# A change to a kernel

A Trainium2 kernel in raw Bass for eight cores. Each change is traced through the code before it is run; then its result is given, and at the end why.

## The inputs

From the reference program:

~~~python
D_MODEL = 1024
BATCH = 1
SEQ = 1024
DEPTH = 1
HEAD_DIM = 64
N_Q_HEADS = 8
N_KV_HEADS = 2
Q_PER_KV = N_Q_HEADS // N_KV_HEADS
ATTN_WIDTH = N_Q_HEADS * HEAD_DIM
KV_WIDTH = N_KV_HEADS * HEAD_DIM
WINDOW = 128
BLOCK = 128
ROPE_THETA = 500000.0
ROT_DIM = HEAD_DIM // 4
POOL_WINDOWS = (2, 4, 8, 16)
N_POOL_GROUPS = len(POOL_WINDOWS)
POOL_WIDTH = D_MODEL - ATTN_WIDTH
POOL_GROUP_WIDTH = POOL_WIDTH // N_POOL_GROUPS
MIX_WIDTH = ATTN_WIDTH + POOL_WIDTH
IN_PROJ_WIDTH = ATTN_WIDTH + 2 * KV_WIDTH + POOL_WIDTH
D_FF = 2816
FFN_RESIDUAL_WEIGHT = 0.5
LN_EPS = 1e-5
DEEPNORM_ALPHA = (2.0 * DEPTH) ** 0.25
DEEPNORM_BETA = (8.0 * DEPTH) ** -0.25
N_SUBLAYERS = 3
ADA_WIDTH = 3 * N_SUBLAYERS * D_MODEL
NEG_INF = -1e30
kernel_name = "hymba_swa_sink_multiscale_pool_macaron_deepnorm_adaln"
_drawn_inputs = setup_inputs
def setup_inputs(seed: int = 0) -> dict:
    key = jax.random.key(seed)
    ks = jax.random.split(key, 24)
    L, D = DEPTH, D_MODEL
    def nrm(k, shape, scale):
        return jax.random.normal(k, shape, jnp.float32) * scale
    v_cols = jnp.ones((IN_PROJ_WIDTH,), jnp.float32).at[
        ATTN_WIDTH + KV_WIDTH:ATTN_WIDTH + 2 * KV_WIDTH].set(DEEPNORM_BETA)
    return {
        "x": nrm(ks[0], (BATCH, SEQ, D), 1.0),
        "c": nrm(ks[1], (BATCH, D), 1.0),
        "w_ada": nrm(ks[2], (L, D, ADA_WIDTH), 0.1 * D ** -0.5),
        "b_ada": nrm(ks[3], (L, ADA_WIDTH), 0.01),
        "ffn1_w1": nrm(ks[4], (L, D, D_FF), D ** -0.5),
        "ffn1_w3": nrm(ks[5], (L, D, D_FF), D ** -0.5),
        "ffn1_w2": nrm(ks[6], (L, D_FF, D), DEEPNORM_BETA * D_FF ** -0.5),
        "ln1_g": 1.0 + nrm(ks[7], (L, D), 0.05),
        "ln1_b": nrm(ks[8], (L, D), 0.05),
        "w_in": nrm(ks[9], (L, D, IN_PROJ_WIDTH), D ** -0.5) * v_cols,
        "b_in": nrm(ks[10], (L, IN_PROJ_WIDTH), 0.01),
        "attn_sinks": nrm(ks[11], (L, N_Q_HEADS), 0.5),
        "w_pool": nrm(ks[12], (L, N_POOL_GROUPS, POOL_GROUP_WIDTH, POOL_GROUP_WIDTH), POOL_GROUP_WIDTH ** -0.5),
        "pool_scale": 1.0 + nrm(ks[13], (L, POOL_WIDTH), 0.1),
        "w_out": nrm(ks[14], (L, MIX_WIDTH, D), DEEPNORM_BETA * MIX_WIDTH ** -0.5),
        "b_out": nrm(ks[15], (L, D), 0.01),
        "ln2_g": 1.0 + nrm(ks[16], (L, D), 0.05),
        "ln2_b": nrm(ks[17], (L, D), 0.05),
        "ffn2_w1": nrm(ks[18], (L, D, D_FF), D ** -0.5),
        "ffn2_w3": nrm(ks[19], (L, D, D_FF), D ** -0.5),
        "ffn2_w2": nrm(ks[20], (L, D_FF, D), DEEPNORM_BETA * D_FF ** -0.5),
        "ln3_g": 1.0 + nrm(ks[21], (L, D), 0.05),
        "ln3_b": nrm(ks[22], (L, D), 0.05),
    }
def setup_inputs(seed=0):
    import zlib
    import numpy as np
    out = dict(_drawn_inputs(seed))
    spreads = {}
    factors = {'b_ada': 8.0, 'b_in': 21.408, 'attn_sinks': 30.059, 'b_out': 7.036}
    for name, (base, spread) in spreads.items():
        noise = np.random.default_rng([zlib.crc32(name.encode()), seed]).standard_normal(out[name].shape)
        drawn = base * np.exp(spread * noise) if base else spread * noise
        out[name] = __import__('jax').numpy.asarray(drawn.astype(out[name].dtype))
    for name, factor in factors.items():
        out[name] = (out[name] * factor).astype(out[name].dtype)
    return out
~~~

## The kernel

This version passes the check below. Parts that the changes do not touch are left out, as marked.

~~~python
import concourse.bass as bass
from concourse import mybir
from contextlib import ExitStack
NCORES = 8
P = 128
D = 1024
S = 1024
KC = D // P
H = 512
FF = 2816
BLOCKS = FF // (2 * P)
HEAD = 64
# ... lines 13 to 18 left out
PREV, OWN = 0, 1
ZA, ZB, ZC = BLOCKS, BLOCKS + 1, BLOCKS + 2
G0 = BLOCKS + 3
PANELS = G0 + BLOCKS
Z_COLS = {ZA: (0, 512), ZB: (512, 512), ZC: (1024, 256)}
Z_K, Z_V, Z_Q = 0, 128, 512
Z_POOL = (256, 384, 1024, 1152)
Z_PREV_W = 768
# ... lines 27 to 63 stand in the diff
PLACE = {what: n for n, what in enumerate(STREAM)}
QUARTERED = 6
V_BADA, V_G1, V_B1, V_G2, V_B2, V_BOUT, V_PS = 0, 72, 80, 88, 96, 104, 112
NV = 116
T_ID, T_OWN, T_OWN_T, T_PREV_T, T_ROPE, T_FLAG, T_NEG = 0, 128, 256, 384, 512, 576, 577
NT = 578
U1, U2P, U2O, U3 = 0, 8, 12, 16
def above(eng, sem, n):
    if n > 0:
        eng.wait_ge(sem, n)
def layer(nc, t, o_out):
# ... lines 75 to 77 left out
    def at(name, shape, dtype, offset=None):
# ... lines 79 to 84 left out
        return nc.alloc_sbuf_tensor_at(name, shape, dtype, offset=offset)
# ... lines 86 to 91 left out
    u_hi = at("u_hi", [P, 2, KC, P], f32r)
    u_lo = at("u_lo", [P, 2, KC, P], f32r)
    h = [at(f"h{i}", [P, D], f32) for i in range(2)]
    tmp = at("tmp", [P, D], f32)
# ... lines 96 to 100 left out
    gated = at("gated", [P, 2, 2 * P], f32)
    gt_hi = [at(f"gt_hi{i}", [P, 2, P], f32r) for i in range(2)]
    gt_lo = [at(f"gt_lo{i}", [P, 2, P], f32r) for i in range(2)]
    tables = at("tables", [P, NT], f32)
    vec = at("vec", [P, NV], f32)
    ones = at("ones", [P, P], f32)
    mods = at("mods", [P, 9 * KC], f32)
    coef = at("coef", [P, 3, 2, KC], f32)
# ... lines 109 to 135 left out
    ident = tables[:, T_ID:T_ID + P]
    z = (z_prev, z_own)
    ctx = ExitStack()
    with ctx:
        ps = ctx.enter_context(nc.psum_tensor("ps", [P, 8, H], f32))
        def sem(name):
            return ctx.enter_context(nc.semaphore(name))
        raw_in = [[sem(f"raw_in{s}_{q}") for q in range(GROUPS)] for s in range(RAW)]
        w2_in = [sem(f"w2_in{s}") for s in range(2)]
        vec_in, c_in, tables_in, x_in, sinks_in, mix_in = (sem(n) for n in ("vec_in", "c_in", "tables_in", "x_in", "sinks_in", "mix_in"))
        ones_ok, c_ok, warm_ok, c_spread = sem("ones_ok"), sem("c_ok"), sem("warm_ok"), sem("c_spread")
        high_ok, low_ok = sem("high_ok"), sem("low_ok")
        w2h_ok, w2l_ok = sem("w2h_ok"), sem("w2l_ok")
        ada_sum, mod_ok, coef_ok = sem("ada_sum"), sem("mod_ok"), sem("coef_ok")
        spread_done, gate_ok = sem("spread_done"), sem("gate_ok")
        x_t, u32_ok, uh_ok, u_ready = sem("x_t"), sem("u32_ok"), sem("uh_ok"), sem("u_ready")
        up_done, silu_ok, g_ok, t_done, gh_ok, gl_ok, down_done = (sem(n) for n in (
            "up_done", "silu_ok", "g_ok", "t_done", "gh_ok", "gl_ok", "down_done"))
# ... lines 154 to 157 left out
        diff_done, diff_ok, pool_done, pooled_ok = (sem(n) for n in ("diff_done", "diff_ok", "pool_done", "pooled_ok"))
        sink_ok, sc_done, prev_ok, sel_ok, max_ok, neg_ok, sd_ok, exp_ok, den_ok, rec_ok, prob_ok = (sem(n) for n in (
            "sink_ok", "sc_done", "prev_ok", "sel_ok", "max_ok", "neg_ok", "sd_ok", "exp_ok", "den_ok", "rec_ok", "prob_ok"))
        pt_done, pt_ok, pv_done, attn_ok, turned_ok = (sem(n) for n in ("pt_done", "pt_ok", "pv_done", "attn_ok", "turned_ok"))
# ... lines 162 to 167 stand in the diff
        def part_of(cols, bank):
            return ps[:, bank, 0:cols.stop - cols.start]
        NORM_BANKS = ((0, 1), (6, 7), (6, 7), (6, 7))
        RES_BANKS = {1: (6, 7), 2: (0, 1)}
        def step(e):
            if e < E2:
                return 0, GATINGS[e][0], GATINGS[e][1], GATINGS[e][0]
            return 1, e - E2, OWN, G0 + e - E2
        def panel_used(w):
            if w < BLOCKS:
                return up_done, GATINGS.index((w, OWN)) + 1
            if w < G0:
                return z_done, {ZA: 2, ZB: 3, ZC: 5}[w]
            return up_done, E2 + w - G0 + 1
# ... lines 182 to 185 left out
        def w2_used(v):
            return down_through(GATINGS.index((v, OWN)) if v < BLOCKS else E2 + v - BLOCKS)
        def used(n):
            kind, x = STREAM[n]
            return {"w": panel_used(x), "wo": (part_done, PARTS_BEFORE[2] + 1 + 2 * x), "ada": (ada_sum, GROUPS * (x + 1))}[kind]
        def landed(eng, n, q):
            if n < QUARTERED:
                eng.wait_ge(raw_in[n % RAW][q], 16 * (n // RAW + 1))
            else:
                eng.wait_ge(raw_in[n % RAW][0], 16 * (n // RAW + 1))
        def width(w):
            return Z_COLS[w][1] if w in Z_COLS else H
# ... lines 198 to 211 stand in the diff
                dst = raw[n % RAW]
                if kind == "ada":
                    dst, src = piece[n % RAW], t["ada"][x]
                elif kind == "wo":
                    src = t["w_out"][x]
                elif x < BLOCKS:
                    src = t["up"][0, x]
                elif x < G0:
                    src = t["w_in"][:, :, Z_COLS[x][0]:Z_COLS[x][0] + Z_COLS[x][1]]
                    dst = dst[:, :, 0:width(x)]
# ... lines 222 to 229 stand in the diff
                    sp.dma_start(dst[:, :, :], src).then_inc(raw_in[n % RAW][0], 16)
            def load_w2(v):
                if v == BLOCKS:
                    sp.wait_ge(pv_done, 2)
                elif v >= 2 and v != BLOCKS + 1:
# ... lines 235 to 250 stand in the diff
            sp.wait_ge(stored, 32)
        @block.gpsimd
        def _(pool):
            pool.memset(ones[:, :], 1.0).then_inc(ones_ok, 1)
            pool.memset(half_pow, -0.5).then_inc(ones_ok, 1)
            def rows(dst, name, landed):
                pool.dma_start(dst, t[name].broadcast_to([P, t[name].shape[1]])).then_inc(landed, 16)
            pool.wait_ge(ada_sum, EARLY * GROUPS)
            rows(sinks[:, 0:NH], "sinks", sinks_in)
# ... lines 260 to 264 left out
            rows(b_in[:, :], "b_in", mix_in)
# ... lines 266 to 270 left out
            rows(g3_row, "ln3_g", last_in)
            rows(b3_row, "ln3_b", last_in)
            power(3)
        @block.tensor
        def _(pe):
            def panel_product(out, w, tile, k0, k1, base=None, per=2, first=False, last=KC - 1):
# ... lines 277 to 283 stand in the diff
                    pe.matmul(out, x_h, high[hs][:, k, 0:n], start=(k == 0), stop=False)
                    pe.matmul(out, x_h, low[ls][:, k, 0:n], start=False, stop=False)
# ... lines 286 to 296 stand in the diff
                    return mm
            def gated_transposes(e):
                pe.wait_ge(g_ok, e + 1)
                if e >= 2:
                    pe.wait_ge(gl_ok, e - 1)
# ... lines 302 to 308 stand in the diff
                v = BLOCKS * f + i
                s, last = v % 2, i == BLOCKS - 1
                pe.wait_ge(gl_ok, e + 1)
                pe.wait_ge(w2l_ok, 2 * v + 2)
                for cols, at_bank in PARTS[tile if f == 0 else 3]:
                    out = part_of(cols, at_bank)
                    for j in range(2):
                        pe.matmul(out, gt_hi[e % 2][:, j], w2_hi[s][:, j, cols], start=(i == 0 and j == 0), stop=False)
                        pe.matmul(out, gt_hi[e % 2][:, j], w2_lo[s][:, j, cols], start=False, stop=False)
                        mm = pe.matmul(out, gt_lo[e % 2][:, j], w2_hi[s][:, j, cols], start=False, stop=(last and j == 1))
                    if last:
                        mm.then_inc(part_done, 1)
                if not last:
                    mm.then_inc(down_done, 1)
            def spread(g, half, out):
                unit = GATES[g]
                pe.wait_ge(mod_ok, 2 * (pieces_of(unit) - 1 + half))
                for c in range(KC // 2):
                    k = unit * KC + KC // 2 * half + c
                    mm = pe.transpose(ps[:, out, c * P:(c + 1) * P], mods[:, k:k + 1].broadcast_to([P, P]), ident)
                mm.then_inc(spread_done, 1)
            def norm_transposes(l, tile):
                for k in range(KC):
                    if k % 4 == 0:
                        pe.wait_ge(n_ok, 2 * l + k // 4 + 1)
                    mm = pe.transpose(ps[:, NORM_BANKS[l][k // 4], k % 4 * P:(k % 4 + 1) * P], h[tile][:, k * P:(k + 1) * P], ident)
                    if k % 4 == 3:
                        mm.then_inc(nt_done, 1)
            def residual_transposes(l):
                for half in range(2):
                    pe.wait_ge(turned_ok, 8 * (l - 1) + 4 * half + 4)
                    for c in range(4):
                        mm = pe.transpose(ps[:, RES_BANKS[l][half], c * P:(c + 1) * P], turned[:, 4 * half + c], ident)
                    mm.then_inc(res_t, 1)
            pe.wait_ge(ones_ok, 2)
            pe.wait_ge(c_in, 16)
            for half in range(2):
                mm = pe.matmul(ps[:, TR + half], ones[0:1, :], c_one[:, half * H:(half + 1) * H], start=True, stop=True)
            mm.then_inc(c_spread, 1)
            pe.wait_ge(tables_in, 16)
            pe.wait_ge(x_in, 32)
            for k in range(KC):
                for tile in range(2):
                    n = k % 2 * 2 + tile
                    mm = pe.transpose(ps[:, k // 2, n * P:(n + 1) * P], h[tile][:, k * P:(k + 1) * P], ident)
# ... lines 354 to 373 stand in the diff
            down(E2 - 1)
            pe.wait_ge(g_ok, E2)
            def project(w, tile, out, k0=0, k1=KC, base=None):
                mm = panel_product(ps[:, out, 0:width(w)], w, tile, k0, k1, base, first=tile == PREV or w == ZB)
                if k1 == KC:
                    mm.then_inc(z_done, 1)
            project(ZA, PREV, 4, 0, 6, U2P)
            pe.wait_ge(gl_ok, E2)
            norm_transposes(1, OWN)
            project(ZA, PREV, 4, 6, KC, U2P)
            project(ZA, OWN, 0, base=U2O)
            project(ZB, OWN, 1, 0, 4)
            pe.wait_ge(rope_ok, 2)
            for tile in range(2):
                mm = pe.transpose(ps[:, 2, tile * P:(tile + 1) * P], z[tile][:, Z_K:Z_K + P], ident)
            mm.then_inc(kt_done, 1)
# ... lines 390 to 393 left out
            for c in range(PER_KV):
                mm = pe.transpose(ps[:, 3, c * P:(c + 1) * P], z_own[:, Z_Q + c * P:Z_Q + (c + 1) * P], ident)
            mm.then_inc(qt_done, 1)
            pe.wait_ge(z_ok, 1)
            project(ZC, OWN, 4)
            def out_product(part, ks, first, last):
# ... lines 400 to 403 left out
                for k in ks:
                    mm = pe.matmul(out, mixed[:, k], raw[n % RAW][:, k, cols.start - j * H:cols.stop - j * H],
                                   start=(first and k == ks[0]), stop=(last and k == ks[-1]))
                return mm
            def scores(kv):
                rows = slice(kv * HEAD, (kv + 1) * HEAD)
                above(pe, sel_ok, kv)
                for c in range(PER_KV):
                    mm = pe.matmul(ps[:, c // 2, c % 2 * 2 * P:(c % 2 + 1) * 2 * P], q_t[rows, c],
                                   k_t[rows].rearrange("p t n -> p (t n)"), start=True, stop=True)
                mm.then_inc(sc_done, 1)
            def prob_transposes(kv):
                pe.wait_ge(prob_ok, kv + 1)
                for c in range(PER_KV):
                    mm = pe.transpose(ps[:, TR + kv, c * P:(c + 1) * P], probs[:, kv, c], ident)
                mm.then_inc(pt_done, 1)
            def values(kv):
                rows = slice(kv * HEAD, (kv + 1) * HEAD)
                pe.wait_ge(pt_ok, 2 * kv + 2)
                for tile in (OWN, PREV):
                    v = z[tile][:, Z_V + kv * HEAD:Z_V + (kv + 1) * HEAD]
                    mm = pe.matmul(ps[rows, 2], v, pt[:, tile].rearrange("p c n -> p (c n)"), start=(tile == OWN), stop=(tile == PREV))
                mm.then_inc(pv_done, 1)
# ... lines 427 to 434 left out
            for g in range(4):
                for tile in range(2):
                    mm = pe.matmul(ps[:, 2, g * P:(g + 1) * P], pool_group(tile, g), window[:, tile, g],
                                   start=(tile == 0), stop=(tile == 1))
            mm.then_inc(diff_done, 1)
            scores(1)
            pe.wait_ge(diff_ok, 1)
            for g in range(4):
                mm = pe.matmul(ps[:, 3, g * P:(g + 1) * P], w_pool[:, g], diff_t[:, g], start=True, stop=True)
            mm.then_inc(pool_done, 1)
# ... lines 445 to 450 left out
            spread(1, 0, 3)
            pe.wait_ge(sel_ok, 2)
            spread(1, 1, 0)
            values(1)
            for part in PARTS[2][1:]:
                out_product(part, (4, 5, 6, 7), True, False)
            pe.wait_ge(attn_ok, 2)
# ... lines 458 to 464 stand in the diff
                if i > 0:
# ... lines 466 to 478 stand in the diff
            def high_part(w, q0, q1):
                n, width_w = PLACE["w", w], width(w)
                if w >= HIGH and q0 == 0:
                    act.wait_ge(*panel_used(w - HIGH))
                for q in range(q0, q1):
                    landed(act, n, q)
                    k = slice(2 * q, 2 * q + 2)
                    act.activation(high[w % HIGH][:, k, 0:width_w], raw[n % RAW][:, k, 0:width_w], ACT.Copy).then_inc(high_ok, 1)
            def w2_high(v, j):
                if j == 0:
                    act.wait_ge(w2_in[v % 2], 16 * (v // 2 + 1))
                    if v >= 2:
                        act.wait_ge(*w2_used(v - 2))
                act.activation(w2_hi[v % 2][:, j], w2_raw[v % 2][:, j], ACT.Copy).then_inc(w2h_ok, 1)
            def silu(e):
# ... lines 494 to 505 stand in the diff
                act.wait_ge(coef_ok, 3 * sub)
                for k in range(KC):
                    if k % 4 == 0:
                        act.wait_ge(nt_done, 2 * l + k // 4 + 1)
                    act.activation(tmp[:, k * P:(k + 1) * P], ps[:, NORM_BANKS[l][k // 4], k % 4 * P:(k % 4 + 1) * P], ACT.Identity,
                                   bias=coef[:, sub, 1, k:k + 1], scale=coef[:, sub, 0, k:k + 1]).then_inc(u32_ok, 1)
            def residual(l):
                act.wait_ge(keep_ok, 5)
                act.wait_ge(u_ready, (U2O, U3)[l - 1] + KC // 2)
                for k in range(KC):
                    act.activation(turned[:, k], ps[:, NORM_BANKS[l][k // 4], k % 4 * P:(k % 4 + 1) * P], ACT.Identity,
                                   bias=keep[:, l - 1, 1, k:k + 1], scale=keep[:, l - 1, 0, k:k + 1]).then_inc(turned_ok, 1)
            def residual_store(l):
                for half in range(2):
                    act.wait_ge(res_t, 2 * (l - 1) + half + 1)
                    act.activation(h[0][:, half * H:(half + 1) * H], ps[:, RES_BANKS[l][half]], ACT.Copy).then_inc(res_ok, 1)
            def gate_store(g, half, bank):
                act.wait_ge(spread_done, 2 * g + half + 1)
                if g > 0:
                    act.wait_ge(gated_sum, PARTS_BEFORE[g + 1])
                act.activation(gate[:, half * H:(half + 1) * H], ps[:, bank], ACT.Copy,
                               scale=1.0 if GATES[g] == GT2 else 0.5).then_inc(gate_ok, 1)
            def spread_gate(e):
                if e in SPREAD_AT:
                    gate_store(*SPREAD_AT[e], TR + e % 2)
# ... lines 531 to 533 left out
            load_table(ACT.Silu)
            act.wait_ge(c_spread, 1)
            act.activation(c_row[:, :], ps[:, TR:TR + 2].rearrange("p b n -> p (b n)"), ACT.Silu).then_inc(c_ok, 1)
            for q in range(EARLY):
                act.wait_ge(mod_ok, 2 * (q + 1))
# ... lines 539 to 557 stand in the diff
                gated_high(2 * i)
                high_part(i + 1, 2, 4)
                spread_gate(2 * i + 1)
                silu(2 * i + 1)
                for j in range(2):
                    w2_high(i + 1, j)
                gated_high(2 * i + 1)
                spread_gate(2 * i + 2)
            e = E2 - 4
            silu(e)
            high_part(BLOCKS - 1, 0, 4)
            gated_high(e)
            silu(e + 1)
# ... lines 571 to 586 left out
            act.activation(k_t[:, :, :], ps[:, 2, 0:2 * P].rearrange("p (t n) -> p t n", t=2), ACT.Copy).then_inc(kt_ok, 1)
            act.wait_ge(qt_done, 1)
            act.activation(q_t[:, :, :], ps[:, 3].rearrange("p (c n) -> p c n", c=PER_KV), ACT.Copy).then_inc(qt_ok, 1)
            def pooled():
                act.wait_ge(pool_done, 1)
                for g in range(4):
                    act.activation(mixed[:, 4 + g], ps[:, 3, g * P:(g + 1) * P], ACT.Copy, scale=vec[:, V_PS + g:V_PS + g + 1]).then_inc(pooled_ok, 1)
            def prev_scores(kv):
                act.wait_ge(sc_done, kv + 1)
                src = ps[:, 0:2].rearrange("p b (c k) -> p (b c) k", c=2)[:, :, 0:P]
                act.activation(probs[:, kv], src, ACT.Identity, bias=tables[:, T_NEG:T_NEG + 1],
                               scale=tables[:, T_FLAG:T_FLAG + 1]).then_inc(prev_ok, 1)
# ... lines 599 to 605 left out
            def attended(kv):
                rows = slice(kv * HEAD, (kv + 1) * HEAD)
                act.wait_ge(pv_done, kv + 1)
                act.activation(mixed[rows, 0:PER_KV], ps[rows, 2].rearrange("p (c n) -> p c n", c=PER_KV), ACT.Copy).then_inc(attn_ok, 1)
# ... lines 610 to 612 left out
            act.activation(diff_t[:, :, :], ps[:, 2].rearrange("p (g n) -> p g n", g=4), ACT.Copy).then_inc(diff_ok, 1)
# ... lines 614 to 617 left out
            load_table(ACT.Silu)
            attended(0)
            gate_store(1, 0, 3)
            gate_store(1, 1, 0)
            high_part(G0, 0, 1)
            attended(1)
# ... lines 624 to 630 stand in the diff
                silu(e)
                for j in range(2):
                    w2_high(BLOCKS + i, j)
                if i + 2 < BLOCKS:
                    high_part(G0 + i + 2, 0, 2)
                if i == 0:
                    residual_store(2)
# ... lines 638 to 644 stand in the diff
                for j in range(j0, j1):
                    dve.wait_ge(w2h_ok, 2 * v + j + 1)
# ... lines 647 to 656 stand in the diff
                for g in range(g0, g1):
                    if a < EARLY:
                        out = coef[:, 0, g // 2, 2 * a + g % 2:2 * a + g % 2 + 1]
                    else:
                        k = unit_half(a)[0] * KC + GROUPS * unit_half(a)[1] + g
                        out = mods[:, k:k + 1]
                    landed(dve, n, g)
                    row = piece[n % RAW][:, g]
                    dve.scalar_tensor_tensor(row, row, 1.0, c_row[:, :], ALU.mult, ALU.mult, accum_out=out).then_inc(ada_sum, 1)
            def ada_store(a):
                dve.wait_ge(ada_sum, GROUPS * (a + 1))
                if a < EARLY:
                    for x, (unit, plus) in enumerate(((SC1, 1.0), (SH1, 0.0))):
                        b = V_BADA + unit * KC + 2 * a
                        y = coef[:, 0, x, 2 * a:2 * a + 2]
                        dve.scalar_tensor_tensor(y, y, plus, vec[:, b:b + 2], ALU.add, ALU.add).then_inc(mod_ok, 1)
                    return
                unit, half = unit_half(a)
                b = unit * KC + GROUPS * half
                y = mods[:, b:b + GROUPS]
                dve.scalar_tensor_tensor(y, y, 1.0 if unit in GATES else 0.0, vec[:, V_BADA + b:V_BADA + b + GROUPS],
                                         ALU.add, ALU.add).then_inc(mod_ok, 2)
            def coefs(s):
# ... lines 680 to 682 left out
                dve.wait_ge(mod_ok, 2 * pieces_of((SC2, SC3)[s - 1]))
                dve.scalar_tensor_tensor(a, sc, 1.0, g, ALU.add, ALU.mult).then_inc(coef_ok, 1)
                dve.scalar_tensor_tensor(b, sc, 1.0, beta, ALU.add, ALU.mult).then_inc(coef_ok, 1)
                dve.wait_ge(coef_ok, 3 * s - 1)
                dve.tensor_tensor(b, b, sh, ALU.add).then_inc(coef_ok, 1)
            def keep_coefs(l):
                g, beta = (vec[:, v:v + KC] for v in ((V_G1, V_B1), (V_G2, V_B2))[l - 1])
                dve.tensor_scalar(keep[:, l - 1, 0], g, ALPHA, None, ALU.mult).then_inc(keep_ok, 1)
                if l == 2:
                    dve.tensor_scalar(keep[:, 1, 1], beta, ALPHA, None, ALU.mult).then_inc(keep_ok, 1)
                    return
                bias = small[:, 64:64 + KC]
                dve.wait_ge(mod_ok, 2 * pieces_of(GT2))
                dve.tensor_tensor(bias, mods[:, GT2 * KC:(GT2 + 1) * KC], vec[:, V_BOUT:V_BOUT + KC], ALU.mult).then_inc(keep_ok, 1)
                dve.wait_ge(keep_ok, 4)
                dve.scalar_tensor_tensor(keep[:, 0, 1], beta, ALPHA, bias, ALU.mult, ALU.add).then_inc(keep_ok, 1)
# ... lines 699 to 705 stand in the diff
                for pair in range(KC // 2):
                    u = tmp[:, 2 * pair * P:(2 * pair + 2) * P].rearrange("p (k n) -> p k n", k=2)
                    x_h, x_l = u_hi[:, tile, 2 * pair:2 * pair + 2], u_lo[:, tile, 2 * pair:2 * pair + 2]
                    dve.wait_ge(u32_ok, KC * (l + 1) + 2 * pair + 2)
                    dve.tensor_copy(x_h, u).then_inc(uh_ok, 1)
                    dve.wait_ge(uh_ok, KC + KC // 2 * l + pair + 1)
                    dve.tensor_tensor(x_l, u, x_h.bitcast(f32), ALU.subtract).then_inc(u_ready, 1)
            def norm_stats(l):
                x = h[0] if l == 0 else h[1]
                dve.wait_ge(gate_ok, (2, 2, 4, 6)[l])
                dve.wait_ge(u_ready, (U2P, U2O, U3, U3 + KC // 2)[l])
                before = PARTS_BEFORE[l]
                for i, (cols, bank) in enumerate(PARTS[l]):
                    dve.wait_ge(part_done, before + i + 1)
                    dve.tensor_tensor(tmp[:, cols], part_of(cols, bank), gate[:, cols], ALU.mult).then_inc(gated_sum, 1)
                    dve.wait_ge(gated_sum, before + i + 1)
                    if l >= 2:
                        dve.wait_ge(res_ok, 2 * (l - 2) + cols.start // H + 1)
                        dve.tensor_tensor(x[:, cols], tmp[:, cols], h[0][:, cols], ALU.add).then_inc(ln_in, 1)
                    else:
                        dve.scalar_tensor_tensor(x[:, cols], x[:, cols], ALPHA, tmp[:, cols], ALU.mult, ALU.add).then_inc(ln_in, 1)
# ... lines 727 to 731 left out
                dve.tensor_scalar(var_eps, mean_var[:, 1:2], EPS, None, ALU.add).then_inc(ln_var, 1)
            def normalise(l):
                x = h[0] if l == 0 else h[1]
                dve.wait_ge(ln_rstd, l + 1)
# ... lines 736 to 765 stand in the diff
                gate_product(2 * i)
                low_part(dve, i + 1, 0, 2)
                for a, g in sums[:n // 4]:
                    ada(a, g, g + 1)
                gated_low(2 * i)
                for a in sums_in(i - 1)[1]:
                    ada_store(a)
                for a, g in sums[n // 4:n - n // 3]:
                    ada(a, g, g + 1)
                gate_product(2 * i + 1)
                low_part(dve, i + 1, 2, 4)
                for a, g in sums[n - n // 3:]:
                    ada(a, g, g + 1)
                gated_low(2 * i + 1)
# ... lines 780 to 791 left out
            dve.tensor_scalar(neg_sinks, sinks[:, 0:NH], -1.0, None, ALU.mult).then_inc(sink_ok, 1)
# ... lines 793 to 811 left out
            def z_store(n):
# ... lines 813 to 818 left out
                dve.tensor_tensor(z[tile][:, to:to + cn], ps[:, z_bank[n], 0:cn], b_in[:, c0:c0 + cn], ALU.add).then_inc(z_ok, 1)
            def rotate(r, tile, c0, heads, stored_z):
                x = z[tile][:, c0:c0 + heads * HEAD].rearrange("p (h d) -> p h d", h=heads)
                half = HEAD // 8
# ... lines 823 to 828 left out
                dve.tensor_tensor(straight, x[:, :, 0:2 * half], cos, ALU.mult).then_inc(rope_part, 1)
                dve.tensor_tensor(crossed[:, :, 0:half], x[:, :, half:2 * half], sin[:, :, 0:half], ALU.mult).then_inc(rope_part, 1)
                dve.tensor_tensor(crossed[:, :, half:2 * half], x[:, :, 0:half], sin[:, :, half:2 * half], ALU.mult).then_inc(rope_part, 1)
                dve.wait_ge(rope_part, 3 * (r + 1))
                dve.tensor_tensor(x[:, :, 0:2 * half], straight, crossed, ALU.add).then_inc(rope_ok, 1)
            def softmax(kv):
# ... lines 835 to 841 left out
                dve.scalar_tensor_tensor(neg_max[kv], row_max[kv], -HEAD ** -0.5, neg_sinks[:, PER_KV * kv:PER_KV * (kv + 1)],
                                         ALU.mult, ALU.min).then_inc(neg_ok, 1)
                dve.wait_ge(neg_ok, kv + 1)
                dve.tensor_tensor(sink_sh[kv], neg_max[kv], sinks[:, PER_KV * kv:PER_KV * (kv + 1)], ALU.add).then_inc(sd_ok, 1)
            def probabilities(kv):
# ... lines 847 to 851 left out
                dve.tensor_tensor(probs[:, kv], probs[:, kv], recip[kv].unsqueeze(2).broadcast_to([P, PER_KV, P]), ALU.mult).then_inc(prob_ok, 1)
            def masked(kv):
                dve.wait_ge(pt_done, kv + 1)
                above(dve, pv_done, kv)
                for tile, m in ((OWN, T_OWN_T), (PREV, T_PREV_T)):
                    dve.tensor_tensor(pt[:, tile], ps[:, TR + kv].rearrange("p (c n) -> p c n", c=PER_KV),
                                      tables[:, m:m + P].unsqueeze(1).broadcast_to([P, PER_KV, P]), ALU.mult).then_inc(pt_ok, 1)
# ... lines 859 to 881 left out
            for a in ADA_MIX:
                ada_store(a)
            coefs(2)
            low_part(dve, G0, 0, 4)
            norm_stats(2)
            normalise(2)
            low_part(dve, G0 + 1, 0, 1)
            input_parts(2, OWN)
            low_part(dve, G0 + 1, 1, 4)
            for e in range(E2, E2 + BLOCKS):
                i = e - E2
                gate_product(e)
# ... lines 894 to 907 stand in the diff
                x = h[1][:, cols]
                dve.scalar_tensor_tensor(x, x, mean_var[:, 0:1], g3_row[:, cols], ALU.subtract, ALU.mult).then_inc(centred, 1)
                if half == 0:
                    dve.wait_ge(ln_rstd, 4)
                dve.wait_ge(centred, half + 1)
                dve.scalar_tensor_tensor(x, x, rstd, b3_row[:, cols], ALU.mult, ALU.add).then_inc(out_ok, 1)
def _tables(core):
    import numpy as np
    i, j = np.arange(P)[:, None], np.arange(P)[None, :]
    tables = np.zeros((P, NT), np.float32)
    tables[:, T_ID:T_ID + P] = i == j
    tables[:, T_OWN:T_OWN + P] = j <= i
    tables[:, T_OWN_T:T_OWN_T + P] = i <= j
# ... lines 921 to 937 left out
def kernel(**inputs):
# ... lines 939 to 950 left out
    ada = v["w_ada"].T.reshape(9, KC, P, D)
    early = [np.concatenate([ada[u, 2 * q:2 * q + 2] for u in (SC1, SH1)]) for q in range(EARLY)]
    late = [ada[unit, GROUPS * half:GROUPS * (half + 1)] for unit, half in map(unit_half, range(EARLY, PIECES))]
    up, down = [], []
    for f in ("ffn1", "ffn2"):
        w1, w3 = (v[f + n].reshape(D, BLOCKS, 2 * P) for n in ("_w1", "_w3"))
        up.append(np.concatenate([w1, w3], axis=2).reshape(KC, P, BLOCKS, H).transpose(2, 1, 0, 3))
# ... lines 958 to 972 left out
    for core in range(NCORES):
        rows = np.stack([x[core - 1] if core else np.zeros_like(x[0]), x[core]])
        tables, window = _tables(core)
# ... lines 976 to 982 left out
~~~

## The check

Each version is built for the chip and then run in the instruction-level simulator with its race detector on. The run must end, and the outputs must be finite and agree with the reference within bounds. A version can fail by a data race, a semaphore race, a deadlock, NaN or inf, wrong values, a read of memory that it has not written, or a refusal by the build. The simulator fills memory that was never written with NaN and refuses most reads of bytes that still belong to an earlier tile. The race detector takes semaphore waits and drains, with what follows from them, as order. Queue order serves between TensorE's matmuls and transposes, except in the row-tile case below; on another engine it does not order a compute instruction's write after an earlier compute instruction's read, whatever the distance. It also counts as data races, when nothing orders them, two engines on one PSUM bank and 32-partition quadrant, reads included; two matmuls from different row tiles of one tiling mode into one bank and quadrant; and two Pool instructions in which different Q7 cores both read or both write the same 16 partitions, the cores being counted from each operand's start partition. A wait on an engine's compute instruction covers its earlier compute instructions. Most reads of SBUF or PSUM bytes last written under another tensor's name are refused, padding included.

## Change 1, to the kernel above

~~~diff
--- before.py
+++ after.py
@@ -27,37 +27,41 @@
 GATINGS = [(b, tile) for b in range(BLOCKS - 2) for tile in (PREV, OWN)]
 GATINGS += [(b, tile) for tile in (PREV, OWN) for b in (BLOCKS - 2, BLOCKS - 1)]
 E2 = len(GATINGS)
-BUSY = range(1, BLOCKS - 2)
+FIRST = 2
+FRONT = 2 * FIRST
+BUSY = range(FIRST, BLOCKS - 2)
 GROUPS = H // P
 EARLY = 4
 SH1, SC1, GT1, SH2, SC2, GT2, SH3, SC3, GT3 = range(9)
-LATE = (GT1, GT2, SH2, SC2, SH3, SC3, GT3)
+LATE = (GT1, SH2, SC2, GT2, SH3, SC3, GT3)
 GATES = (GT1, GT2, GT3)
 PIECES = EARLY + 2 * len(LATE)
 def unit_half(a):
     return LATE[(a - EARLY) // 2], (a - EARLY) % 2
 def pieces_of(unit):
     return EARLY + 2 * (LATE.index(unit) + 1)
-ADA_AHEAD = {2: (4,), 3: (5,), 4: (6, 7), 5: (8,), 6: (9, 10), 7: (11,), 8: (12, 13)}
-SUMS_IN = {2: 4, 3: 6, 4: 6, 5: 6, 6: 6, 7: 6, 8: 6}
-ADA_LAST, ADA_MIX, ADA_END = 14, (15, 16), 17
+ADA_AHEAD = {2: (4,), 3: (5,), 4: (6, 7), 5: (8,), 6: (9,), 7: (10, 11), 8: (12,)}
+SUMS_IN = {2: 4, 3: 6, 4: 6, 5: 6, 6: 6, 7: 4, 8: 4}
+ADA_LAST, ADA_MIX, ADA_END = 13, (14, 15), (16, 17)
 def sums_in(b):
     before, through = (sum(n for x, n in SUMS_IN.items() if x < b + y) for y in (0, 1))
     return [(EARLY + n // GROUPS, n % GROUPS) for n in range(before, through)], range(EARLY + before // GROUPS, EARLY + through // GROUPS)
 SPREAD_AT = {11: (0, 0), 12: (0, 1)}
 def stream():
-    order = [("ada", 0), ("ada", 1), ("ada", 2), ("w", 0), ("ada", 3), ("w", 1), ("w2", 0), ("w", 2), ("w2", 1)]
-    for b in BUSY:
+    order = [("ada", 0), ("w", 0), ("w", 1), ("ada", 1), ("ada", 2), ("ada", 3), ("w2", 0), ("w", 2), ("w2", 1)]
+    for b in range(1, BLOCKS - 2):
         ahead = [("ada", a) for a in ADA_AHEAD.get(b + 1, ())]
         order += ahead[:1] + [("w2", b + 1), ("w", b + 2)] + ahead[1:]
-    order += [("ada", ADA_LAST), ("w", ZA), ("w2", BLOCKS - 1), ("w", ZB), ("w", ZC)] + [("ada", a) for a in ADA_MIX]
+    order += [("ada", ADA_LAST), ("w2", BLOCKS - 1), ("w", ZA), ("w", ZB), ("w", ZC)] + [("ada", a) for a in ADA_MIX]
     order += [("wo", 0), ("wo", 1)] + [("w", w) for w in range(G0, G0 + 3)] + [("w2", BLOCKS), ("w2", BLOCKS + 1)]
-    order += [("w", G0 + b) for b in range(3, 7)]
+    order += [("w", G0 + b) for b in range(3, 6)]
     for b in range(2, BLOCKS):
-        order += [("w2", BLOCKS + b)] + ([("w", G0 + b + 5)] if b + 5 < BLOCKS else [])
-        if b == BLOCKS - 4:
-            order.append(("ada", ADA_END))
+        order += [("w2", BLOCKS + b)] + ([("w", G0 + b + 4)] if b + 4 < BLOCKS else [])
+        if b in ADA_END_AT:
+            order.append(("ada", ADA_END[ADA_END_AT.index(b)]))
     return order
+ADA_END_AT = (3, 6)
+ADA_SUMS = ((4, 5), (7, 8))
 RAW, HIGH = 6, 2
 ORDER = stream()
 STREAM = [what for what in ORDER if what[0] != "w2"]
@@ -162,6 +166,12 @@
         res_t, res_ok, keep_ok = sem("res_t"), sem("res_ok"), sem("keep_ok")
         last_in, centred, out_ok, stored = sem("last_in"), sem("centred"), sem("out_ok"), sem("stored")
         UP, TR = 4, 6
+        def up_bank(e):
+            return UP + (e if e < FRONT else e % 2)
+        def tr_bank(e):
+            return 2 + e if e < 2 else TR + e % 2
+        def tick(w, q):
+            return FIRST * q + w + 1 if w < FIRST else 4 * w + q + 1
         halves, parts = (slice(0, H), slice(H, D)), (slice(0, H), slice(H, H + 2 * P), slice(H + 2 * P, D))
         PARTS = [list(zip(cols, banks)) for cols, banks in ((halves, (0, 1)), (halves, (2, 3)), (parts, (4, 5, 1)), (halves, (2, 3)))]
         PARTS_BEFORE = [sum(len(p) for p in PARTS[:l]) for l in range(5)]
@@ -198,14 +208,14 @@
         def low_part(eng, w, q0, q1):
             s = PLACE["w", w] % RAW
             for q in range(q0, q1):
-                eng.wait_ge(high_ok, 4 * w + q + 1)
+                eng.wait_ge(high_ok, tick(w, q))
                 k, n = slice(2 * q, 2 * q + 2), width(w)
                 eng.tensor_tensor(low[s][:, k, 0:n], raw[s][:, k, 0:n], high[w % HIGH][:, k, 0:n].bitcast(f32),
                                   ALU.subtract).then_inc(low_ok, 1)
         block = ctx.enter_context(nc.Block())
         @block.sync
         def _(sp):
-            def load(n):
+            def load(n, only=None):
                 kind, x = STREAM[n]
                 if n >= RAW:
                     sp.wait_ge(*used(n - RAW))
@@ -222,8 +232,8 @@
                 else:
                     src = t["up"][1, x - G0]
                 if n < QUARTERED:
-                    rows = src.shape[1] // GROUPS
-                    for q in range(GROUPS):
+                    for q in range(GROUPS) if only is None else (only,):
+                        rows = src.shape[1] // GROUPS
                         part = slice(q * rows, (q + 1) * rows)
                         sp.dma_start(dst[:, part], src[:, part]).then_inc(raw_in[n % RAW][q], 16)
                 else:
@@ -235,16 +245,21 @@
                     sp.wait_ge(*w2_used(v - 2))
                 sp.dma_start(w2_raw[v % 2][:, :, :], t["down"][v // BLOCKS, v % BLOCKS]).then_inc(w2_in[v % 2], 16)
             sp.dma_start(c_one, t["c"]).then_inc(c_in, 16)
-            for kind, x in ORDER:
+            load(PLACE["ada", 0])
+            sp.dma_start(vec[:, :], t["vec"]).then_inc(vec_in, 16)
+            sp.dma_start(tables[:, :], t["tables"]).then_inc(tables_in, 16)
+            for tile in range(2):
+                sp.dma_start(h[tile][:, :], t["x_rows"][tile]).then_inc(x_in, 16)
+            for q in range(EARLY):
+                if q > 0:
+                    load(PLACE["ada", q])
+                for w in range(FIRST):
+                    load(PLACE["w", w], q)
+            for kind, x in ORDER[QUARTERED:]:
                 if kind == "w2":
                     load_w2(x)
-                    continue
-                load(PLACE[kind, x])
-                if (kind, x) == ("ada", 0):
-                    sp.dma_start(vec[:, :], t["vec"]).then_inc(vec_in, 16)
-                    sp.dma_start(tables[:, :], t["tables"]).then_inc(tables_in, 16)
-                    for tile in range(2):
-                        sp.dma_start(h[tile][:, :], t["x_rows"][tile]).then_inc(x_in, 16)
+                else:
+                    load(PLACE[kind, x])
             for half, cols in enumerate(halves):
                 sp.wait_ge(out_ok, half + 1)
                 sp.dma_start(o_out[:, cols], h[1][:, cols]).then_inc(stored, 16)
@@ -277,7 +292,7 @@
                 hs, ls, n = w % HIGH, PLACE["w", w] % RAW, width(w)
                 for k in range(k0, k1):
                     if k % 2 == 0 and first:
-                        pe.wait_ge(low_ok, 4 * w + k // 2 + 1)
+                        pe.wait_ge(low_ok, tick(w, k // 2))
                     if base is not None and k % per == 0:
                         pe.wait_ge(u_ready, base + k // per + 1)
                     x_h, x_l = u_hi[:, tile, k], u_lo[:, tile, k]
@@ -286,11 +301,11 @@
                     mm = pe.matmul(out, x_l, high[hs][:, k, 0:n], start=False, stop=(k == last))
                 return mm
             def bank(e):
-                return ps[:, UP + e % 2]
+                return ps[:, up_bank(e)]
             def up(e, k0=0, k1=KC, base=None):
                 f, i, tile, w = step(e)
-                if k0 == 0 and e >= 2:
-                    pe.wait_ge(g_ok, e - 1)
+                if k0 == 0:
+                    pe.wait_ge(g_ok, e - 3 if e < FRONT + 2 else e - 1)
                 mm = panel_product(bank(e), w, tile, k0, k1, base, first=tile == PREV or f == 1)
                 if k1 == KC:
                     mm.then_inc(up_done, 1)
@@ -302,7 +317,7 @@
                 if e in SPREAD_AT:
                     pe.wait_ge(gate_ok, 2 * SPREAD_AT[e][0] + SPREAD_AT[e][1] + 1)
                 for j in range(2):
-                    mm = pe.transpose(ps[:, TR + e % 2, j * P:(j + 1) * P], gated[:, e % 2, j * P:(j + 1) * P], ident)
+                    mm = pe.transpose(ps[:, tr_bank(e), j * P:(j + 1) * P], gated[:, e % 2, j * P:(j + 1) * P], ident)
                 mm.then_inc(t_done, 1)
             def down(e):
                 f, i, tile, w = step(e)
@@ -354,20 +369,31 @@
                 if k % 2 == 1:
                     mm.then_inc(x_t, 1)
             for q in range(EARLY):
-                for tile in range(2):
-                    mm = panel_product(bank(tile), 0, tile, 2 * q, 2 * q + 2, U1, per=1, first=tile == PREV)
+                for e in range(FRONT):
+                    f, i, tile, w = step(e)
+                    mm = panel_product(bank(e), w, tile, 2 * q, 2 * q + 2, U1, per=1, first=tile == PREV)
                     if q == EARLY - 1:
                         mm.then_inc(up_done, 1)
             gated_transposes(0)
-            for e in range(2, E2):
+            gated_transposes(1)
+            down(0)
+            gated_transposes(2)
+            down(1)
+            gated_transposes(3)
+            up(4)
+            down(2)
+            up(5, 0, 4)
+            gated_transposes(4)
+            up(5, 4, KC)
+            down(3)
+            down(4)
+            for e in range(FRONT + 2, E2):
                 up(e, 0, 4)
                 gated_transposes(e - 1)
                 if e in SPREAD_AT:
                     pe.wait_ge(gl_ok, e - 1)
                     spread(*SPREAD_AT[e], TR + e % 2)
                 up(e, 4, KC)
-                if e == 2:
-                    down(0)
                 down(e - 1)
             gated_transposes(E2 - 1)
             norm_transposes(0, PREV)
@@ -458,7 +484,6 @@
             for part in PARTS[2]:
                 out_product(part, (0, 1, 2, 3), False, True).then_inc(part_done, 1)
             norm_transposes(2, OWN)
-            spread(2, 0, 0)
             for e in range(E2, E2 + BLOCKS):
                 i = e - E2
                 up(e, 0, 4, U3 if i == 0 else None)
@@ -466,13 +491,13 @@
                     gated_transposes(e - 1)
                 up(e, 4, KC, U3 if i == 0 else None)
                 if i == 0:
-                    pe.wait_ge(gate_ok, 5)
                     residual_transposes(2)
                 else:
                     down(e - 1)
             gated_transposes(E2 + BLOCKS - 1)
             pe.wait_ge(res_ok, 4)
-            spread(2, 1, 1)
+            for half in range(2):
+                spread(2, half, half)
             down(E2 + BLOCKS - 1)
         @block.scalar
         def _(act):
@@ -494,12 +519,12 @@
                 act.wait_ge(up_done, e + 1)
                 if e >= 2:
                     act.wait_ge(t_done, e - 1)
-                act.activation(gated[:, e % 2], ps[:, UP + e % 2, 0:2 * P], ACT.Silu).then_inc(silu_ok, 1)
+                act.activation(gated[:, e % 2], ps[:, up_bank(e), 0:2 * P], ACT.Silu).then_inc(silu_ok, 1)
             def gated_high(e):
                 act.wait_ge(t_done, e + 1)
                 if e >= 2:
                     act.wait_ge(*down_through(e - 2))
-                src = ps[:, TR + e % 2, 0:2 * P].rearrange("p (j n) -> p j n", j=2)
+                src = ps[:, tr_bank(e), 0:2 * P].rearrange("p (j n) -> p j n", j=2)
                 act.activation(gt_hi[e % 2][:, :, :], src, ACT.Copy).then_inc(gh_ok, 1)
             def modulate(l):
                 sub = 1 + l // 2
@@ -539,19 +564,28 @@
                 act.wait_ge(x_t, q + 1)
                 above(act, u_ready, 2 * q - 2)
                 for k in (2 * q, 2 * q + 1):
-                    act.activation(tmp[:, k % 4 * 2 * P:(k % 4 + 1) * 2 * P], ps[:, q, k % 2 * 2 * P:(k % 2 + 1) * 2 * P], ACT.Identity,
-                                   bias=coef[:, 0, 1, k:k + 1], scale=coef[:, 0, 0, k:k + 1]).then_inc(u32_ok, 1)
-                if q == 2:
-                    high_part(0, 0, 4)
-            high_part(1, 0, 4)
+                    src, m = ps[:, q, k % 2 * 2 * P:(k % 2 + 1) * 2 * P], coef[:, 0]
+                    act.activation(tmp[:, k % 4 * 2 * P:(k % 4 + 1) * 2 * P], src, ACT.Identity,
+                                   bias=m[:, 1, k:k + 1], scale=m[:, 0, k:k + 1]).then_inc(u32_ok, 1)
+                    act.activation(u_hi[:, :, k], src.rearrange("p (t n) -> p t n", t=2), ACT.Identity,
+                                   bias=m[:, 1, k:k + 1], scale=m[:, 0, k:k + 1]).then_inc(uh_ok, 1)
+                for w in range(FIRST):
+                    high_part(w, q, q + 1)
             silu(0)
             silu(1)
             gated_high(0)
             for j in range(2):
                 w2_high(0, j)
             gated_high(1)
+            silu(2)
+            silu(3)
+            high_part(2, 0, 4)
+            gated_high(2)
             for j in range(2):
                 w2_high(1, j)
+            gated_high(3)
+            for j in range(2):
+                w2_high(2, j)
             for i in BUSY:
                 silu(2 * i)
                 high_part(i + 1, 0, 2)
@@ -624,7 +658,6 @@
             high_part(G0, 1, 4)
             high_part(G0 + 1, 0, 4)
             modulate(2)
-            gate_store(2, 0, 0)
             residual(2)
             for e in range(E2, E2 + BLOCKS):
                 i = e - E2
@@ -638,7 +671,8 @@
                 gated_high(e)
                 if i + 2 < BLOCKS:
                     high_part(G0 + i + 2, 2, 4)
-            gate_store(2, 1, 1)
+            for half in range(2):
+                gate_store(2, half, half)
         @block.vector
         def _(dve):
             def w2_low(v, j0, j1):
@@ -647,10 +681,10 @@
                     dve.tensor_tensor(w2_lo[v % 2][:, j], w2_raw[v % 2][:, j], w2_hi[v % 2][:, j].bitcast(f32), ALU.subtract).then_inc(w2l_ok, 1)
             def gate_product(e):
                 dve.wait_ge(silu_ok, e + 1)
-                dve.tensor_tensor(gated[:, e % 2], gated[:, e % 2], ps[:, UP + e % 2, 2 * P:4 * P], ALU.mult).then_inc(g_ok, 1)
+                dve.tensor_tensor(gated[:, e % 2], gated[:, e % 2], ps[:, up_bank(e), 2 * P:4 * P], ALU.mult).then_inc(g_ok, 1)
             def gated_low(e):
                 dve.wait_ge(gh_ok, e + 1)
-                src = ps[:, TR + e % 2, 0:2 * P].rearrange("p (j n) -> p j n", j=2)
+                src = ps[:, tr_bank(e), 0:2 * P].rearrange("p (j n) -> p j n", j=2)
                 dve.tensor_tensor(gt_lo[e % 2][:, :, :], src, gt_hi[e % 2][:, :, :].bitcast(f32), ALU.subtract).then_inc(gl_ok, 1)
             def ada(a, g0=0, g1=GROUPS):
                 n = PLACE["ada", a]
@@ -699,7 +733,6 @@
             def first_input(k):
                 u = tmp[:, k % 4 * 2 * P:(k % 4 + 1) * 2 * P].rearrange("p (t n) -> p t n", t=2)
                 dve.wait_ge(u32_ok, k + 1)
-                dve.tensor_copy(u_hi[:, :, k], u).then_inc(uh_ok, 1)
                 dve.wait_ge(uh_ok, k + 1)
                 dve.tensor_tensor(u_lo[:, :, k], u, u_hi[:, :, k].bitcast(f32), ALU.subtract).then_inc(u_ready, 1)
             def input_parts(l, tile):
@@ -736,30 +769,27 @@
                 for cols in halves:
                     dve.tensor_scalar(x[:, cols], x[:, cols], mean_var[:, 0:1], rstd, ALU.subtract, ALU.mult).then_inc(n_ok, 1)
             dve.wait_ge(c_ok, 1)
-            ada(0)
-            dve.wait_ge(vec_in, 16)
-            ada_store(0)
-            for q in (1, 2):
-                ada(q, 0, 2)
-                first_input(2 * q - 2)
-                first_input(2 * q - 1)
-                ada(q, 2, 4)
+            for q in range(EARLY):
+                ada(q)
+                if q == 0:
+                    dve.wait_ge(vec_in, 16)
                 ada_store(q)
-            first_input(4)
-            first_input(5)
-            low_part(dve, 0, 0, 4)
-            ada(3)
-            ada_store(3)
-            first_input(6)
-            first_input(7)
-            low_part(dve, 1, 0, 2)
+                low_part(dve, 0, q, q + 1)
+                first_input(2 * q)
+                first_input(2 * q + 1)
+                low_part(dve, 1, q, q + 1)
             gate_product(0)
-            low_part(dve, 1, 2, 4)
             gate_product(1)
             gated_low(0)
             w2_low(0, 0, 2)
             gated_low(1)
+            gate_product(2)
+            gate_product(3)
+            gated_low(2)
+            low_part(dve, 2, 0, 4)
             w2_low(1, 0, 2)
+            gated_low(3)
+            w2_low(2, 0, 2)
             for i in BUSY:
                 sums = sums_in(i)[0]
                 n = len(sums)
@@ -894,14 +924,16 @@
                 w2_low(BLOCKS + i, 0, 2)
                 if i + 2 < BLOCKS:
                     low_part(dve, G0 + i + 2, 0, 2)
-                if i == BLOCKS - 2:
-                    ada(ADA_END, 2, 4)
-                    ada_store(ADA_END)
+                for n, a in enumerate(ADA_END):
+                    if i == ADA_SUMS[n][1]:
+                        ada(a, 2, 4)
+                        ada_store(a)
                 gated_low(e)
                 if i + 2 < BLOCKS:
                     low_part(dve, G0 + i + 2, 2, 4)
-                if i in (BLOCKS - 4, BLOCKS - 3):
-                    ada(ADA_END, i + 4 - BLOCKS, i + 5 - BLOCKS)
+                for n, a in enumerate(ADA_END):
+                    if i == ADA_SUMS[n][0]:
+                        ada(a, 0, 2)
             norm_stats(3)
             dve.wait_ge(last_in, 32)
             for half, cols in enumerate(halves):
~~~

### Trace

1. The hunks, in order.
 - Constants: FIRST=2, FRONT=4, BUSY=range(2,9); new LATE order, ADA tables and stream order.
 - New `up_bank`, `tr_bank`, `tick`.
 - `low_part` and `panel_product` wait by `tick`.
 - SP: `load(n, only)` with interleaved quarters of panels 0 and 1.
 - `up` has a new `g_ok` threshold; transposes use `tr_bank`.
 - PE head: four products by quarters, then a hand-ordered start.
 - PE tail: `spread(2, ...)` moves to the end and `gate_ok, 5` goes.
 - ACT: bank functions, a direct `u_hi` write, a new head, both `gate_store(2, ...)` last.
 - DVE: bank functions, `first_input` loses its copy, new head, ada 16 and 17 in the last loop.

2. Stream. BLOCKS=11, E2=22, G0=14. STREAM begins a0, w0, w1, a1, a2, a3 (n=0..5), then w2, a4, w3, a5, w4, a6, w5, a7, a8, w6, a9, w7, a10, w8, a11, a12, w9, w10, a13, ZA, ZB, ZC, a14, a15, wo0, wo1 (n=31), G0..G0+7 (32..39), a16 (40), G0+8..G0+10 (41..43), a17 (44). PIECES=4+14=18, and every piece and panel appears once. ORDER[:6] holds no "w2", so `ORDER[QUARTERED:]` starts at w2 block 0. The six first loads reach all four quarter semaphores once each. Nothing is skipped or doubled.

3. Ticks. ACT runs `high_part(0,q)`, `high_part(1,q)` for each q, so `high_ok` gives w0: 1,3,5,7 and w1: 2,4,6,8. `tick(0,q)=2q+1` and `tick(1,q)=2q+2` match. Panel 2 gives 9..12 = 4·2+q+1. DVE issues `low_part` in the same order, so `low_ok` matches.

4. Does the first phase lock up? DVE at q: `ada(q)`, `ada_store` (mod_ok 2q+2), low 0, two `first_input`, low 1. ACT at q needs mod_ok 2q+2, x_t q+1, and u_ready 2q-2 (q=3: 4, given by DVE's q=1). DVE then needs high_ok 2q+1, u32_ok, and uh_ok 2q+2, all from ACT's same q. No cycle. The u_ready wait also protects `tmp`: k=4 reuses the slot of k=0, and u_ready 2 covers its reader.

5. Direct `u_hi`. ACT writes `u_hi[:, :, k]` [P,2,128] in f32r from PSUM, a kind of write that `gt_hi` already gets. DVE waits `u32_ok, k+1` and `uh_ok, k+1` before subtracting; PE waits `u_ready, k+1`, so it follows both writers. ACT makes 8 `uh_ok` increments, so `KC + KC // 2 * l + pair + 1` in `input_parts` still fits. DVE increments it only after waiting for 8. The same scale, bias and source feed both writes, so high plus low remains u.

6. Banks 6 and 7 in the first phase. `c_row` is read from `ps[:, TR:TR + 2]`, and gatings 2 and 3 now accumulate there. The first such matmul follows PE's wait for low_ok 1; DVE had waited c_ok first. The order holds, also across the K=1 matmul's row tile. Each `start` clears only its own bank, and the four groups occupy banks 4, 5, 6, 7.

7. Head transposes. gt(0) and gt(1) write banks 2 and 3, which held x. g_ok 1 comes through silu_ok, covering ACT's earlier x reads. down(0) writes banks 0,1; down(1) writes banks 2,3 only after gl_ok 2, when both readers are done. gt(2) writes bank 6, whose product was read by silu(2) and gate_product(2): g_ok 3 closes it. gt(3), bank 7: g_ok 4. gt(4), bank 6 again: gl_ok 3. up(4), bank 4: g_ok 1; up(5), bank 5: g_ok 2; up(6), bank 4: g_ok 5 = gating 4. All counts name the right reader.

8. Head as a queue system. ACT: silu 0,1, gh0, w2h0, gh1, silu 2,3, high 2, gh2, w2h1, gh3, w2h2. DVE: gp0, gp1, gl0, w2l0, gl1, gp2, gp3, gl2, low 2, w2l1, gl3, w2l2. PE: gt0, gt1, d0, gt2, d1, gt3, up4, d2, half of up5, gt4, rest, d3, d4. gh2 needs t_done 3 and d0; gh3 needs t_done 4 and d1, which precedes gt3. up4 needs low_ok 12, whose producer needs only gt2. d2 needs gl_ok 3 and w2l_ok 4. w2h2 needs d1 and a load behind a4 (up_done 2). gt4 needs g_ok 5: silu(4) needs up_done 5 and t_done 3. All are satisfiable. `high[0]` for panel 2 waits up_done 2, which also covers low 0's reads.

9. Busy loop, i=2: sums a4; panel 3 (n=8) needs up_done 4 and w2 block 2. i=5: w6 (n=15) needs ada_sum 24, reached at i=3; a9 (n=16) needs up_done 10. i=8: w9 (n=22) needs ada_sum 40 (a9, i=6) and down(13). SUMS_IN totals 36 groups, a4..a12. Stores fall at i=3: a4; 4: a5; 5: a6,a7; 6: a8; 7: a9,a10; 8: a11. The gate spreads at e=11,12 need mod_ok 10 and 12, ready by i=4. a12's and a13's stores stand in left-out lines.

10. LATE order. coefs(1) waits mod_ok 20, covering SH2 (6,7) and SC2 (8,9). GT2 (10,11) gives 24 for `keep_coefs(1)`; a11 is stored within the busy loop. coefs(2) waits 32, reached after a14 and a15. w2 block 10 before ZA waits only for down(17), while ZA's high part waits for up_done 21 anyway.

11. Second FFN. G0+6 follows w2 13 (down(22)) and up_done 23, and is wanted at i=4. G0+10 follows down(26) and up_done 28, and is wanted at i=8. a16 needs up_done 25 and is used at i=4,5; a17 needs up_done 29 and is used at i=7,8. `ada_store` waits 68 and 72, both exact.

12. Removed `gate_ok, 5`. Is bank 0 still being read when `residual_transposes(2)` writes it? Its last ACT reader is `gate_store(1, 1, 0)`, ahead of `residual(2)` on ACT, and PE waits turned_ok 12. Bank 1's reader, norm_stats(2), precedes the U3 u_ready that up(22) waited for. Closed.

13. Late spreads. They write banks 0,1 after `res_ok, 4`, with mod_ok 34 and 36 available at i=5 and i=8. down(32) uses banks 2,3. `gate_store(2, ...)` waits spread_done 5, 6 and gated_sum 7 before overwriting `gate`; norm_stats(3) waits gate_ok 6. Ordered.

14. Weighing: the riskiest new access is PE accumulating gating 2 into bank 6 and transposing over it. The low_ok 1 wait (behind c_ok) and `pe.wait_ge(g_ok, e + 1)` close it. Left-out lines remain the only doubt, and no printed line fails. The forecast is a pass.

Verdict before the run: it passes the check (chance of passing: 85 in 100).

### Result

The version passed the check.

## Why change 1 passed

A near version deadlocked:

~~~text
DeadlockException: Deadlock detected!
simulate(): machine quiescent with 38 timeline(s) still parked — deadlock:
  core 0 I-158: parked on SemWait { wait: SyncWait { sync_type: semaphore, id: 155, ant_name: Some("down_done"), wait_mode: sem_ge_imm, wait_value: Some(6), wait_reg: None }, receive_overhead_ns: 0 }
  core 0 I-2263: parked on SemWait { wait: SyncWait { sync_type: semaphore, id: 152, ant_name: Some("t_done"), wait_mode: sem_ge_imm, wait_value: Some(6), wait_reg: None }, receive_overhead_ns: 4 }
[cut]
~~~

From that version to this one:

~~~diff
--- before.py
+++ after.py
@@ -585,4 +585,6 @@
                 w2_high(1, j)
             gated_high(3)
+            for j in range(2):
+                w2_high(2, j)
             for i in BUSY:
                 silu(2 * i)
@@ -788,4 +790,5 @@
             w2_low(1, 0, 2)
             gated_low(3)
+            w2_low(2, 0, 2)
             for i in BUSY:
                 sums = sums_in(i)[0]
~~~

The rewritten head runs gatings 0 to 3 by hand and moves `BUSY` from 1 to `FIRST` = 2. The busy loop converts w2 block i+1, so its first trip now makes block 3. Block 2 must come from the head, where the old loop's i = 1 trip made it. ACT's `w2_high(2, j)` and DVE's `w2_low(2, 0, 2)` do this. They raise `w2h_ok` and `w2l_ok` to 6, which `down(4)` needs through `pe.wait_ge(w2l_ok, 2 * v + 2)` with v = 2. The rule comes from the code: these counts are absolute, so every block must be converted once, in order.

The near version lacks exactly those lines. `w2l_ok` stops at 4 and PE parks in `down(4)`. ACT's block 3 lifts `w2h_ok` only to 6, while DVE's `w2_low` for block 3 needs 7, so DVE cannot lift `w2l_ok` even if it gets that far; its place in the busy loop is in left-out lines. Four downs have counted. The parked wait on `down_done` 6 is likely SP's load of block 4 into block 2's slot, and the one on `t_done` 6 is likely ACT's `gated_high(5)`, since `gated_transposes(5)` stands behind `down(4)`. The message names neither call nor engine.

A chip has the same semaphore cycle; not run there.

The trace in hindsight. The forecast was right. Step 8 decided it: it queued w2h2 and w2l2 before the busy loop and found the events satisfiable. It never wrote down that `down(4)` needs `w2l_ok` 6, nor that the loop starts at block 3, so the key dependence was covered but not named. Step 9 left the stores of a12 and a13 to left-out lines; the pass settles that doubt for the simulator. The pass also agrees with steps 6 and 7 on the reuse of banks 6 and 7, and with steps 12 and 13 on the removed `gate_ok` wait and the late spreads.

To carry over. When a software-pipelined loop starts later and its first trips are written out by hand, list every item each engine prepared one trip ahead, and check that the new head still makes it exactly once, so that absolute semaphore counts reach the first consumer.
